# A change to a kernel

A Trainium2 kernel in raw Bass. Each change is traced through the code before it is run; then its result is given, and at the end why.

## The inputs

From the reference program:

~~~python
D_MODEL = 1024
BATCH = 1
SEQ = 512
DEPTH = 2
DEC_BATCH = 8
DEC_SEQ = 16
PAST_LEN = 512
CHUNK = 64
MIX_WIDTH = D_MODEL
RET_HEADS = 4
RET_HEAD_DIM = 64
RET_WIDTH = RET_HEADS * RET_HEAD_DIM
FOX_HEADS = 8
FOX_HEAD_DIM = 64
FOX_WIDTH = FOX_HEADS * FOX_HEAD_DIM
CONV_DIM = MIX_WIDTH - RET_WIDTH - FOX_WIDTH
CONV_W = 3
FFN_CONV_W = 3
D_FF = 256 * ((8 * D_MODEL // 3 + 255) // 256)
FOX_QBLOCK = 128
ROPE_BASE = 10000.0
NORM_EPS = 1e-6
PROJ_SIZES = (RET_WIDTH,) * 4 + (FOX_WIDTH,) * 3 + (FOX_HEADS,) + (CONV_DIM,) * 3
PROJ_DIM = sum(PROJ_SIZES)
kernel_name = "hybrid_streaming_retention_fox_conv"
_drawn_inputs = setup_inputs
def setup_inputs(seed: int = 0) -> dict:
    key = jax.random.key(seed)
    ks = jax.random.split(key, 24)
    f32 = jnp.float32
    nrm = lambda k, shape, sc: jax.random.normal(k, shape, f32) * sc
    return {
        "x_prompt": nrm(ks[0], (BATCH, SEQ, D_MODEL), 1.0),
        "x_sample": nrm(ks[1], (DEC_BATCH, DEC_SEQ, D_MODEL), 1.0),
        "cache_fox_k": nrm(ks[2], (DEPTH, DEC_BATCH, PAST_LEN, FOX_HEADS, FOX_HEAD_DIM), 1.0),
        "cache_fox_v": nrm(ks[3], (DEPTH, DEC_BATCH, PAST_LEN, FOX_HEADS, FOX_HEAD_DIM), 1.0),
        "cache_fox_logf": jax.nn.log_sigmoid(jax.random.uniform(ks[4], (DEPTH, DEC_BATCH, PAST_LEN, FOX_HEADS), f32, 1.0, 6.0)),
        "state_ret": nrm(ks[5], (DEPTH, DEC_BATCH, RET_HEADS, RET_HEAD_DIM, RET_HEAD_DIM), 0.3),
        "state_conv": nrm(ks[6], (DEPTH, DEC_BATCH, CONV_W - 1, CONV_DIM), 1.0),
        "state_ffn_conv": nrm(ks[7], (DEPTH, DEC_BATCH, FFN_CONV_W - 1, D_FF), 1.0),
        "norm_mix": 1.0 + nrm(ks[8], (DEPTH, D_MODEL), 0.02),
        "w_in": nrm(ks[9], (DEPTH, D_MODEL, PROJ_DIM), D_MODEL ** -0.5),
        "ret_gn_gain": 1.0 + nrm(ks[10], (DEPTH, RET_WIDTH), 0.02),
        "fox_q_gain": 1.0 + nrm(ks[11], (DEPTH, FOX_HEADS, FOX_HEAD_DIM), 0.02),
        "fox_k_gain": 1.0 + nrm(ks[12], (DEPTH, FOX_HEADS, FOX_HEAD_DIM), 0.02),
        "fox_f_bias": jax.random.uniform(ks[13], (DEPTH, FOX_HEADS), f32, 1.0, 6.0),
        "conv_w": nrm(ks[14], (DEPTH, CONV_W, CONV_DIM), CONV_W ** -0.5),
        "w_out": nrm(ks[15], (DEPTH, MIX_WIDTH, D_MODEL), MIX_WIDTH ** -0.5),
        "norm_ffn": 1.0 + nrm(ks[16], (DEPTH, D_MODEL), 0.02),
        "w_gate": nrm(ks[17], (DEPTH, D_MODEL, D_FF), D_MODEL ** -0.5),
        "w_up": nrm(ks[18], (DEPTH, D_MODEL, D_FF), D_MODEL ** -0.5),
        "ffn_conv_w": nrm(ks[19], (DEPTH, FFN_CONV_W, D_FF), FFN_CONV_W ** -0.5),
        "w_down": nrm(ks[20], (DEPTH, D_FF, D_MODEL), D_FF ** -0.5),
    }
def setup_inputs(seed=0):
    import zlib
    import numpy as np
    out = dict(_drawn_inputs(seed))
    spreads = {}
    factors = {'ret_gn_gain': 6.532, 'fox_q_gain': 8.0, 'fox_k_gain': 2.873}
    for name, (base, spread) in spreads.items():
        noise = np.random.default_rng([zlib.crc32(name.encode()), seed]).standard_normal(out[name].shape)
        drawn = base * np.exp(spread * noise) if base else spread * noise
        out[name] = __import__('jax').numpy.asarray(drawn.astype(out[name].dtype))
    for name, factor in factors.items():
        out[name] = (out[name] * factor).astype(out[name].dtype)
    return out
~~~

## The kernel

This version passes the check below. Parts that the changes do not touch are left out, as marked.

~~~python
from contextlib import ExitStack
import numpy as np
import concourse.bass as bass
from concourse import mybir
F32 = mybir.dt.float32
F32R = mybir.dt.float32r
BF16 = mybir.dt.bfloat16
ACT = mybir.ActivationFunctionType
ALU = mybir.AluOpType
X = mybir.AxisListType.X
P = 128
D = 1024
KT = D // P
SEQ, NB, NS, PAST = 512, 8, 16, 512
NTOK = SEQ + NB * NS
TT = NTOK // P
TP = SEQ // P
TS = TP
DEPTH = 2
RH, HD, FH = 4, 64, 8
# ... lines 21 to 27 left out
HALF = NTOK // 2
# ... lines 29 to 35 left out
XT_PARTS = (0, 1, 2, 4, 6, KT)
# ... lines 37 to 39 left out
FL, CC, CH, CB, WO, G0 = 4, 22, 24, 26, 28, 36
# ... lines 41 to 90 left out
class Banks:
# ... lines 92 to 102 left out
        for _, bank in jobs:
            per[bank] += 1
        self.per = per
        for key, bank in jobs:
# ... lines 107 to 111 left out
        bank, before, per = self.jobs[key]
        v = l * self.n[bank] + (before + 1)
        return v if per is None else v + it * per[bank]
    def bank(self, key):
        return self.jobs[key][0]
# ... lines 117 to 122 left out
    def wait_taken(self, eng, key, l, it=None):
        eng.wait_ge(self.free[self.bank(key)], self.count(key, l, it) + 1)
    def wait_all_taken(self, eng, keys, l):
# ... lines 126 to 263 left out
def gate_tokens(half):
# ... lines 265 to 269 left out
def build(nc, a):
    with ExitStack() as ctx:
        sems = {}
        def sem(name):
            sems[name] = ctx.enter_context(nc.semaphore(name))
            return sems[name]
        bank = [ctx.enter_context(nc.psum_tensor(f"bank{i}", [P, 512], F32)) for i in range(8)]
        B = Banks([sem(f"full{i}") for i in range(8)], [sem(f"free{i}") for i in range(8)])
# ... lines 278 to 334 left out
        (xt, fqT, fkT, fv, h11, h12, guhi, gulo, gact, t2h, t2l, s1, s2) = region(
            [("xt", [P, XT], F32)],
            [("fqT", [P, 4, NTOK], F32), ("fkT", [P, 4, NTOK], F32), ("fv", [P, TT, FW], F32)],
            [("h11", [P, 4, HALF], F32), ("h12", [P, 4, HALF], F32)],
            [("guhi", [P, 2, NTOK], F32R), ("gulo", [P, 2, NTOK], F32R), ("gact", [P, 2, NY], F32),
             ("t2h", [P, 4, HALF], F32R), ("t2l", [P, 4, HALF], F32R), ("s1", [P, 512], F32), ("s2", [P, 512], F32)])
# ... lines 341 to 357 left out
        (upad, ccs, t3h, t3l, kbo, flr, vm, gnd, gnsq, _, roT, lc, lcd, lexp, lcdl) = region(
            [("upad", [P, 2, PADDED], F32), ("ccs", [P, 2, NTOK], F32)],
            [("t3h", [P, 4, HALF], F32R), ("t3l", [P, 4, HALF], F32R)],
# ... lines 361 to 366 left out
        (xn, t1h, t1l, tA, n2, n1, ptr, rso, qw, pf, ps, pTs, ob) = region(
            [("xn", [P, 2, D], F32)],
            [("t1h", [P, 4, HALF], F32R), ("t1l", [P, 4, HALF], F32R)],
# ... lines 370 to 382 left out
        t_full = {"T1": h11, "T2": t2f, "T3": h12, "T4": h21}
        t_hi_lo = {"B11": (hhi[:, 0:4, 0:HALF], hlo[:, 0:4, 0:HALF]), "B21": (hhi[:, 4:8, 0:HALF], hlo[:, 4:8, 0:HALF]),
                   "B22": (hhi[:, 4:8, HALF:], hlo[:, 4:8, HALF:]), "T1": (t1h, t1l), "T2": (t2h, t2l),
                   "T3": (t3h, t3l), "T4": (t4h, t4l)}
        def part(hi, s):
            main, extra = (whi, xhi) if hi else (wlo, xlo)
# ... lines 389 to 391 left out
        def quarter(kind, name):
            j, f = int(name[2]) - 1, int(name[1]) - 1
            s = (LOOP0 + (0 if kind == "g" else 4) + j) % SLOTS
            src = gains[:, :] if kind == "u" and j == 1 else raw[:, s, :]
            return src.rearrange("p (k f c) -> p f k c", k=4, f=2)[:, f]
# ... lines 397 to 438 left out
        h_hi = sem("h_hi")
# ... lines 440 to 467 left out
        fsq = sem("fsq")
        fss = sem("fss")
        frs = sem("frs")
        fn_ready = sem("fn_ready")
        k_stored = [sem(f"k_stored{i}") for i in range(2)]
        stores = sem("stores")
        hist_u = sem("hist_u")
        u_ready = sem("u_ready")
        cat_hi = sem("cat_hi")
        h_full = sem("h_full")
        cat_lo = sem("cat_lo")
        pnorm = sem("pnorm")
        q_ready = sem("q_ready")
        smax = sem("smax")
        u_last = sem("u_last")
        gpad_hist = sem("gpad_hist")
        gconv = sem("gconv")
        gsilu = sem("gsilu")
        gu_hi = sem("gu_hi")
        gu_ready = sem("gu_ready")
# ... lines 488 to 500 left out
        def mark(first, n, key):
            for s_ in range(first, first + n - 1):
                used_index[s_] = len(used_index)
            final[first + n - 1] = key
# ... lines 505 to 508 left out
        for first, k in ((CC, "cc_"), (CH, "ch_"), (CB, "cb_")):
            mark(first, 2, (k, 1, 1))
        for n in range(2):
            mark(WO + 4 * n, 4, ("wo", n, 4))
        mark(G0, 2, ("g", "pro", 1, 1))
        mark(G0 + 2, 2, ("u", "pro", 1, 1))
# ... lines 515 to 559 left out
        def apart(eng):
            eng.sem_inc(parted, 1)
        block = ctx.enter_context(nc.Block())
        def load_x(eng, t):
            src = a["x_prompt"][0, t * P:(t + 1) * P, :] if t < TP else a["x_sample"].rearrange("b s d -> (b s) d")
            eng.dma_start(x[:, t, :], src).then_inc(x_in[t], 16)
        @block.sync
        def _(sp):
            def w_tile(w, l, k, nk, c, n):
                return w[bass.ds(l, 1)].rearrange("o (k p) n -> p (o k) n", p=P)[:, k:k + nk, c:c + n]
            def load(n, l, src, at_event=None):
# ... lines 571 to 575 left out
                apart(sp)
                dst = raw[:, slot(n), 0:width(n)].rearrange("p (k n) -> p k n", k=src.shape[1])
                sp.dma_start(dst, src).then_inc(raw_in[slot(n)], 16)
            def slab_src(n, l):
# ... lines 580 to 588 left out
                if n < G0:
                    c, i = divmod(n - WO, 4)
                    return w_tile(a["w_out"], l, 2 * i, 2, 512 * c, 512)
                w, i = (a["w_gate"], n - G0) if n < G0 + 2 else (a["w_up"], n - G0 - 2)
# ... lines 593 to 612 left out
            def load_xt(i):
                c0, c1 = (KT + NTOK * k if k else 0 for k in XT_PARTS[i:i + 2])
                sp.dma_start(xt[:, c0:c1], a["x_turned"][:, c0:c1]).then_inc(xt_in[i], 16)
# ... lines 616 to 624 left out
            for l in range(DEPTH):
# ... lines 626 to 680 left out
                sp.dma_start(a["s_fox_logf"][bass.ds(l, 1)].rearrange("o b s h -> (o b s) h"),
                             lf[:, TS, :]).then_inc(stores, 16)
# ... lines 683 to 694 left out
                sp.dma_start(a["s_fox_v"][bass.ds(l, 1)].rearrange("o b s h d -> (o b s) (h d)"),
                             fv[:, TS, :]).then_inc(stores, 16)
# ... lines 697 to 768 left out
                def load_up1(it):
                    src = ffn_src(5, it)
                    sp.dma_start(gains[:, :].rearrange("p (k n) -> p k n", k=src.shape[1]), src).then_inc(up1_in, 16)
# ... lines 772 to 805 left out
        def _(pool):
# ... lines 807 to 823 left out
            def norm(which, l):
# ... lines 825 to 829 left out
                for t in range(TT):
                    pool.wait_ge(sumsq, l * (2 * TT) + which * TT + t + 1)
# ... lines 832 to 835 left out
            for l in range(DEPTH):
# ... lines 837 to 852 left out
                apart(pool)
                rsqrt(GV, GQ, GR, TT * RH, 1.0 / HD, gn_r)
                for t in range(TT):
                    pool.wait_ge(fss, l * (2 * TT) + t + 1)
                    apart(pool)
                    rsqrt(FSS[0] + 8 * t, FVAR[0] + 8 * t, FRS[0] + 8 * t, FH, 1.0 / HD, frs, col(FLOOR + t))
                pool.wait_ge(lc_in, l * 64 + 64)
                apart(pool)
# ... lines 861 to 864 left out
                for t in range(TT):
                    pool.wait_ge(fss, l * (2 * TT) + TT + t + 1)
                    apart(pool)
# ... lines 868 to 873 left out
                apart(pool)
# ... lines 875 to 879 left out
                for i in range(4):
                    ft, half = i // 2, i % 2
                    hs = slice(half * HALF, half * HALF + HALF)
# ... lines 883 to 885 left out
                apart(pool)
# ... lines 887 to 893 left out
                for ft in range(2):
                    pool.wait_ge(y_conv, 2 * l + ft + 1)
                    apart(pool)
# ... lines 897 to 900 left out
                def queries(b, u):
                    for par in range(2):
                        dst = qbd[64 * par:64 * par + 64, u, :].rearrange("p (c s) -> p c s", c=4)[:, :, 16 * par:16 * par + 16]
                        src = fqT[64 * par:64 * par + 64, :, SEQ + NS * b:SEQ + NS * b + NS]
                        pool.tensor_copy(dst, src)
# ... lines 906 to 908 left out
                apart(pool)
# ... lines 910 to 913 left out
                for r0 in (0, NB * FH):
                    if r0:
                        pool.drain()
                    for half in range(2):
                        r, c0 = slice(r0, r0 + NB * FH), r0 + 32 * half
                        pool.tensor_copy(heads[half][r, :].rearrange("r (c s) -> r c s", s=NS),
                                         K("ident")[r, c0:c0 + 32].unsqueeze(2).to_broadcast([NB * FH, 32, NS]))
                pool.drain().then_inc(heads_ready, 1)
                pool.wait_ge(bnew_in, (l + 1) * (16 * FH))
                pool.tensor_tensor(bnew[:, :, :], bnew[:, :, :], K("seen").unsqueeze(1).to_broadcast([P, NB, NS]), ALU.add)
                pool.drain().then_inc(bnew_ready, 1)
                B.wait_taken(pool, ("fs", len(fox_units()) - 1, 1), l)
                apart(pool)
                for b in range(NB):
                    if b >= 2:
                        B.wait_full(pool, ("ss", b - 2), l)
                        apart(pool)
# ... lines 931 to 933 left out
                apart(pool)
# ... lines 935 to 949 left out
                def weight_sums(kind, it, before):
                    other = "u" if kind == "g" else "g"
                    for j in range(2):
                        wait_loaded_loop(pool, (0 if kind == "g" else 4) + j, l, it)
                        apart(pool)
                    for name, out, x_, y_, op in (("S1", s1, quarter(kind, "A21"), quarter(kind, "A22"), ALU.add),
                                                  ("S2", s2, by_k(s1[:, :]), quarter(kind, "A11"), ALU.subtract),
                                                  ("S3", s3, quarter(kind, "A11"), quarter(kind, "A21"), ALU.subtract),
                                                  ("S4", s4, quarter(kind, "A12"), by_k(s2[:, :]), ALU.subtract)):
                        if before is not None:
                            wait_lo(pool, wino_event(other, dict(WINO_SUMS)[name]), l, before)
                            apart(pool)
                        pool.tensor_tensor(by_k(out[:, :]), x_, y_, op).then_inc(s_sum, 1)
                        if name in ("S1", "S3"):
                            pool.drain()
                ffn_pads(2)
                weight_sums("g", 0, None)
                pool.wait_ge(tap_first, l * (2 * PAIRS) + 2)
                apart(pool)
                ffn_last(2)
                def ffn_side(it, further):
                    pool.wait_ge(gconv, it * 2 + (l * (2 * PAIRS) + 2))
                    apart(pool)
                    ffn_pads(it * 2 + 4)
                    weight_sums("u", it, it)
                    pool.wait_ge(tap_first, it * 2 + (l * (2 * PAIRS) + 4))
                    apart(pool)
# ... lines 977 to 983 left out
        def _(act):
            split_to = [0]
            def split(n, l):
                wait_loaded(act, n, l)
                if n in (FL, FL + 1):
                    act.activation(forget_part(n), forget_raw(n), ACT.Copy).then_inc(hi_split, 1)
                    return
                act.activation(whi[:, slot(n), 0:width(n)], raw[:, slot(n), 0:width(n)], ACT.Copy).then_inc(hi_split, 1)
# ... lines 992 to 1001 left out
            def part_hi(kind, i, l, it):
                name = WINO[i][1]
                if name in sums:
                    wait_sum(act, kind, name, l, it)
                    src = by_k(sums[name][:, :])
                else:
                    wait_loaded_loop(act, (0 if kind == "g" else 4) + int(name[2]) - 1, l, it)
                    src = quarter(kind, name)
                act.activation(by_k(part(True, wino_block(kind, i))), src, ACT.Copy).then_inc(hi_split, 1)
# ... lines 1011 to 1021 left out
                part_hi("u", i, l, it)
            def down_hi(c, l, it):
                wait_loaded_loop(act, 2 + c, l, it)
                act.activation(whi[:, c, :], raw[:, slot(LOOP0 + 2 + c), :], ACT.Copy).then_inc(hi_split, 1)
            def norm(which, l, splits):
                def rounded(t):
                    for g in range(2):
                        B.wait_full(act, ("hT", which, t, g), l)
# ... lines 1030 to 1042 stand in the diff
                        act.wait_ge(x_done, l * (2 * TT) + (which * TT + TT + t + 1))
# ... lines 1044 to 1060 stand in the diff
                        act.wait_ge(xt_in[XT_PARTS.index(k)], 16)
                    act.activation(hhi[:, k, :], xt[:, KT + NTOK * k:KT + NTOK * (k + 1)], ACT.Copy,
                                   scale=xt[:, k:k + 1]).then_inc(xt_hi, 1)
                hi(0)
                hi(1)
                wait_loaded(act, 0, l)
                act.activation(whi[:, 0, 512:], raw[:, 0, 512:], ACT.Copy).then_inc(hi_split, 1)
                split_to[0] = 1
                upto(1, l)
                hi(2)
                hi(3)
                upto(2, l)
                for k in range(4, KT):
                    hi(k)
# ... lines 1075 to 1086 left out
            def squares_behind(l):
                for t in range(TT):
                    act.wait_ge(x_done, l * (2 * TT) + TT + t + 1)
                    B.wait_full(act, ("hT", 0, TT - 2 + t % 2, 1), l)
# ... lines 1091 to 1104 left out
            for l in range(DEPTH):
                split_to[0] = 0
                def evac(key, out, l, it=None, view=None, scale=1.0):
                    B.wait_full(act, key, l, it)
                    src = bank[B.bank(key)][:, :] if view is None else view(bank[B.bank(key)])
                    act.activation(out, src, ACT.Copy, scale=scale).then_inc(B.free[B.bank(key)], 1)
# ... lines 1111 to 1124 left out
                for half in range(2):
                    evac(("fl", half), flr[:, half * HALF:(half + 1) * HALF], l, view=lambda b: b[:, 0:HALF])
                upto(C0 + 6, l)
                def silu_tile(t):
# ... lines 1129 to 1132 left out
                    act.activation(rv[:, t, :], bk[:, 0:256], ACT.Copy, scale=token_scale(t)).then_inc(B.free[B.bank(("c", 1, t))], 1)
                def turned(name, dst, n, l):
                    for t in range(TT):
                        if name == "rt" and t == TT - 1:
                            for t_ in range(2):
                                silu_tile(t_)
# ... lines 1139 to 1175 left out
                act.activation(ncp[0:FH, :], bank[B.bank("cs")][0:FH, :], ACT.Copy, scale=-1.0).then_inc(B.free[B.bank("cs")], 1)
# ... lines 1177 to 1188 left out
                def tokens_hi(g):
                    w_ = 256 if g < 2 else P
                    B.wait_full(act, ("orT", g), l)
                    act.activation(hhi[:, 0:2, 256 * g:256 * g + w_],
                                   bank[B.bank(("orT", g))][:, :].rearrange("p (r c) -> p r c", r=2)[:, :, 0:w_],
                                   ACT.Copy).then_inc(cat_hi, 1)
                for n in range(NU + 3):
                    if n == 4:
                        B.wait_taken(act, ("cb_", 0, 1), l)
                        B.wait_full(act, ("cb_", 1, 1), l)
                        for ft in range(2):
                            if ft == 1:
                                B.wait_taken(act, ("cb_", 1, 1), l)
                            act.activation(hhi[:, 6 + ft, :], oc[:, ft, :], ACT.Copy).then_inc(cat_hi, 1)
# ... lines 1203 to 1224 left out
                    if n >= 3 and n % 3 == 2:
                        key = ("fo", n // 3 - 1)
                        B.wait_full(act, key, l)
                        act.activation(hhi[:, 1 + n // 3, 0:SEQ], bank[B.bank(key)][:, :], ACT.Copy).then_inc(cat_hi, 1)
                def exps(n):
# ... lines 1230 to 1234 left out
                    c0 = PAST + NS * n
# ... lines 1236 to 1248 left out
                act.activation(hhi[:, 2:6, SEQ:], os_[:, :, :], ACT.Copy).then_inc(cat_hi, 1)
# ... lines 1250 to 1258 left out
                def gate(*parts):
                    for ft, half in parts:
                        key = ("g", "pro", ft, half)
                        B.wait_full(act, key, l)
                        for c0, c1, t0 in gate_pieces(half):
                            src = bank[B.bank(key)][:, c0:c1]
# ... lines 1265 to 1274 left out
                def t_high(i):
                    name = f"T{i}"
                    act.wait_ge(t_sum, l * 4 + i)
                    act.activation(t_hi_lo[name][0][:, :, :], t_full[name][:, :, :], ACT.Copy).then_inc(t_hi, 1)
# ... lines 1279 to 1293 left out
                for i in range(4):
                    if i == 2:
                        wait_used(act, G0 + 2, l)
# ... lines 1297 to 1299 left out
                def copied(kind, name, it):
# ... lines 1301 to 1303 left out
                    for c0, c1, t0 in token_pieces(half):
                        src = bank[B.bank(key)][:, c0:c1]
# ... lines 1306 to 1317 left out
                B.wait_full(act, ("u", "pro", 1, 1), l)
                down_hi(0, l, 0)
                def pair(it, further, first=False):
# ... lines 1321 to 1327 left out
                    act.activation(guhi[:, :, :], gu[:, :, :], ACT.Copy).then_inc(gu_hi, 1)
# ... lines 1329 to 1358 left out
                    else:
# ... lines 1360 to 1365 left out
                        act.activation(guhi[:, 0, 0:HALF], gu[:, 0, 0:HALF], ACT.Copy).then_inc(gu_hi_end, 1)
# ... lines 1367 to 1373 left out
                act.activation(guhi[:, 0, HALF:], gu[:, 0, HALF:], ACT.Copy).then_inc(gu_hi_end, 1)
                act.wait_ge(gu_done, l * PAIRS + PAIRS)
                act.activation(guhi[:, 1, :], gu[:, 1, :], ACT.Copy).then_inc(gu_hi_end, 1)
        @block.vector
        def _(dve):
# ... lines 1379 to 1402 left out
            def part_lo(kind, i, l, it):
# ... lines 1404 to 1406 left out
                src = by_k(sums[name][:, :]) if name in sums else quarter(kind, name)
# ... lines 1408 to 1415 left out
            def norm(which, l, splits, before=lambda t: None):
                def remainder(t):
                    for g in range(2):
                        key = ("hT", which, t, g)
                        dve.wait_ge(h_hi, l * (4 * TT) + which * (2 * TT) + 2 * t + g + 1)
# ... lines 1421 to 1423 left out
                for t in range(TT + 1):
                    if which == 0 or t != TP - 1:
                        before(t)
                    if t < TT:
                        if t == 0:
                            dve.wait_ge(gains_in, 16 * (2 * l + which))
                        if which == 0:
                            if t >= 2:
                                B.wait_full(dve, ("hT", which, t - 2, 1), l)
                            dve.tensor_tensor(xn[:, t % 2, :], x[:, t, :], gains[:, :], ALU.mult).then_inc(xn_ready, 1)
                        else:
                            dve.wait_ge(rstd, l * (2 * TT) + which * TT + t + 1)
# ... lines 1436 to 1449 left out
            def add_last(t, l, columns=(0, 1)):
                for c in columns:
                    key = ("d", "end", c, t)
                    B.wait_full(dve, key, l)
                    dve.tensor_tensor(x[:, t, 512 * c:512 * c + 512], x[:, t, 512 * c:512 * c + 512],
                                      bank[B.bank(key)][:, :], ALU.add).then_inc(B.free[B.bank(key)], 1)
# ... lines 1456 to 1478 left out
            for l in range(DEPTH):
# ... lines 1480 to 1495 left out
                for t in range(TT):
# ... lines 1497 to 1520 left out
                    dve.tensor_tensor(nv[:, :, 1, :], tav[:, :, 1, :], tb[:, :, 1, :], ALU.add).then_inc(rot_ready, 1)
# ... lines 1522 to 1543 left out
                B.wait_taken(dve, ("c", 1, TS), l)
# ... lines 1545 to 1562 left out
                dve.tensor_tensor(pst[:, :, :].rearrange("p c n -> p (c n)"), st[:, 2, :], chunk_of[3],
                                  ALU.add).then_inc(B.free[B.bank("rst")], 1)
# ... lines 1565 to 1580 left out
                for hp in range(2):
                    key = f"rds{hp}"
                    dve.scalar_tensor_tensor(out=s0[:, hp, :], in0=s0[:, hp, :], scalar=K("g16")[:, hp:hp + 1],
                                             in1=bank[B.bank(key)][:, :], op0=ALU.mult,
                                             op1=ALU.add).then_inc(B.free[B.bank(key)], 1)
# ... lines 1586 to 1610 left out
                dve.tensor_reduce(col(GV, 20), gnsq[:, :, :], X, ALU.add).then_inc(gn_v, 1)
# ... lines 1612 to 1618 left out
                for c in (2, 3):
# ... lines 1620 to 1623 left out
                    for t in range(TT + 1):
                        if t < TT:
                            dve.wait_ge(fsq, l * (2 * TT) + i * TT + t + 1)
                            dve.tensor_reduce(col(FSS[i] + 8 * t, 8), heads(tA[:, t % 2, :]), X, ALU.add).then_inc(fss, 1)
# ... lines 1628 to 1650 left out
                    if c == 2:
# ... lines 1652 to 1657 left out
                        dve.tensor_scalar(u_, e, 1.0, None, ALU.add).then_inc(fl_z, 1)
# ... lines 1659 to 1698 left out
                def mul_bank(out_of, key, other):
                    ft, half = key[-2:]
                    for c0, c1, t0 in token_pieces(half):
                        src = bank[B.bank(key)][:, c0:c1]
# ... lines 1703 to 1805 left out
                def maxima(n):
# ... lines 1807 to 1814 left out
                    c0 = PAST + NS * n
                    dve.tensor_tensor_reduce(out=ps[:, n % 2, c0:c0 + NS], in0=bank[B.bank(("sn", n))][:, 0:NS], in1=bnew[:, n, :],
                                             scale=-1.0, scalar=HUGE, op0=ALU.add, op1=ALU.min,
# ... lines 1818 to 1823 left out
                def turned_rows(n):
# ... lines 1825 to 1830 left out
                    for b, c0 in out_rows(n):
                        for par in range(2):
                            src = bk[64 * par:64 * par + 64, c0:c0 + P].rearrange("p (c s) -> p c s", c=4)
                            ins = dve.tensor_copy(os_[64 * par:64 * par + 64, :, NS * b:NS * b + NS],
                                                  src[:, :, 16 * par:16 * par + 16])
                    ins.then_inc(B.free[B.bank(key)], 1)
                def scaled(n):
                    o = SB + 8 * (n % 3)
                    dve.wait_ge(sexp, l * NB + n + 1)
                    dve.tensor_tensor(col(o + 5), col(o + 3), col(o + 4), ALU.add)
# ... lines 1841 to 1866 left out
                def add(key, c, t, it=None):
                    B.wait_full(dve, key, l, it)
                    dve.tensor_tensor(x[:, t, 512 * c:512 * c + 512], x[:, t, 512 * c:512 * c + 512],
                                      bank[B.bank(key)][:, :], ALU.add).then_inc(B.free[B.bank(key)], 1)
                upto(WO + 5, l)
                for t in range(TT):
                    add(("wo", 0, t), 0, t)
                    if t == 1:
                        upto(WO + 6, l)
                upto(WO + 7, l)
                upto(G0, l)
                def complete(t):
# ... lines 1879 to 1887 stand in the diff
                    lo(lo_[:, :, :], t_full[f"T{i}"][:, :, :], hi[:, :, :]).then_inc(t_lo, 1)
                def other_taps(ft, nth_):
                    dve.wait_ge(tap_first, nth_ * 2 + (l * 2 * PAIRS + ft + 1))
                    for j in (1, 2):
                        ins = dve.scalar_tensor_tensor(out=gact[:, ft, :], in0=gpad[:, ft, j:j + NY], scalar=ftap[:, ft, j:j + 1],
                                                       in1=gact[:, ft, :], op0=ALU.mult, op1=ALU.add)
                        if j == 1:
                            dve.drain()
# ... lines 1896 to 1905 stand in the diff
                upto(G0 + 3, l)
                dve.tensor_tensor(h12[:, :, :], h22[:, :, :], h12[:, :, :], ALU.subtract).then_inc(t_sum, 1)
                dve.drain()
                dve.tensor_tensor(h21[:, :, :], h21[:, :, :], t2f[:, :, :], ALU.subtract).then_inc(t_sum, 1)
                t_low(1)
                for i in range(2):
                    part_lo("g", i, l, 0)
# ... lines 1913 to 1924 left out
                for i in range(4):
                    key = ("u", "pro", i // 2, i % 2)
# ... lines 1927 to 1930 left out
                def added(kind, name, it):
# ... lines 1932 to 1935 left out
                    for c0, c1, t0 in token_pieces(half):
                        src = bank[B.bank(key)][:, c0:c1]
                        t1 = None if t0 is None else t0 + c1 - c0
                        out = out_of(ft, t0, t1)
                        ins = dve.tensor_tensor(out, out, by_batch(src) if t0 is None else src, ALU.add)
                    ins.then_inc(B.free[B.bank(key)], 1)
                def first_sums(l):
                    def down_add(n):
                        add(("d", "loop", n // TT, n % TT), n // TT, n % TT, 0)
# ... lines 1945 to 1968 left out
                def turn_sums(it):
                    def down_add(n):
                        add(("d", "loop", n // TT, n % TT), n // TT, n % TT, it)
# ... lines 1972 to 1993 left out
                def pair(it, further, first=False):
                    def down_add(n):
                        add(("d", "loop", n // TT, n % TT), n // TT, n % TT, it)
                    if first:
# ... lines 1998 to 2016 left out
                    if not further:
                        dve.drain()
                        dve.wait_ge(gsilu, it * 2 + (l * (2 * PAIRS) + 4))
                        times(0, 0, HALF).then_inc(gu_first, 1)
# ... lines 2021 to 2025 left out
                    if not further:
                        dve.wait_ge(gu_hi_end, l * 3 + 1)
                        lo(gulo[:, 0, 0:HALF], gu[:, 0, 0:HALF], guhi[:, 0, 0:HALF]).then_inc(gu_half, 1)
# ... lines 2029 to 2032 left out
                    if further:
                        dve.wait_ge(gsilu, it * 2 + (l * (2 * PAIRS) + 4))
                        times(0, 0, SEQ)
                        times(1, HALF, SEQ)
                        times(0, None, None)
                    else:
                        times(0, HALF, SEQ)
                        times(0, None, None).then_inc(gu_mid, 1)
                        times(1, HALF, SEQ)
# ... lines 2042 to 2045 left out
                    dve.tensor_tensor(gu[:, 1, 0:HALF], bank[B.bank(key)][:, 0:HALF], gact[:, 1, 0:HALF],
# ... lines 2047 to 2050 left out
                pair(0, True, first=True)
# ... lines 2052 to 2055 left out
                lo(gulo[:, 0, HALF:], gu[:, 0, HALF:], guhi[:, 0, HALF:]).then_inc(gu_half, 1)
# ... lines 2057 to 2063 left out
        def _(pe):
# ... lines 2065 to 2076 left out
            def wait_h(which, l, t):
                for g in range(2):
                    B.wait_taken(pe, ("hT", which, t, g), l)
            def tm_slab(n, i, last_, acts, nk, kbase, keys, l, tiles=range(TT)):
                ready(n, l)
                s_ = slot(n)
                hi, lo_ = acts
                for t in tiles:
                    out = bank[B.bank(keys[t])][:, :]
                    if i == 0:
                        B.wait_room(pe, keys[t], l)
                    for k in range(nk):
                        ts = slice(t * P, t * P + P)
                        ins = mm3(out, hi[:, kbase + k, ts], lo_[:, kbase + k, ts], whi[:, s_, 512 * k:512 * k + 512],
                                  wlo[:, s_, 512 * k:512 * k + 512], i == 0 and k == 0, last_ and k == nk - 1)
                    if last_:
# ... lines 2093 to 2099 stand in the diff
                    for key in keys:
                        ft, half = key[-2:]
                        ts = tokens(half)
# ... lines 2103 to 2113 stand in the diff
            def transposes(key, parts, l, it=None):
                B.wait_room(pe, key, l, it)
                if parts[0][1].shape[0] < P:
                    apart(pe)
                for dst, src in parts:
                    ins = pe.transpose(dst, src, ident[0:src.shape[0], 0:src.shape[0]])
                fill(ins, key)
# ... lines 2121 to 2128 stand in the diff
                        transposes(key, [(bk[:, k * P:k * P + P], xn[:, t % 2, (4 * g + k) * P:(4 * g + k + 1) * P])
                                         for k in range(4)], l)
                    after(t)
            def turn(name, src, t, l):
                key = (name, t)
                bk = bank[B.bank(key)]
                transposes(key, [(bk[:, k * P:k * P + P], src[:, k * P:k * P + P]) for k in range(4)], l)
            def down_part(t, k, l):
# ... lines 2137 to 2140 left out
                ts, ws = slice(t * P, t * P + P), slice(512 * k, 512 * k + 512)
# ... lines 2142 to 2145 left out
            def down_end(t, l, columns=(0, 1)):
                for c in columns:
                    tm_slab(DLAST + c, 0, True, (guhi, gulo), 2, 0, [("d", "end", c, t_) for t_ in range(TT)], l, tiles=[t])
            def chunk0(i, l, tiles=range(TT)):
                tm_slab(i, i, i == 3, (hhi, hlo), 2, 2 * i, [("c", 0, t) for t in range(TT)], l, tiles=tiles)
            def chunk(c, l, name, ready_):
                for i, t0, t1, t in CHUNK_PARTS:
                    tm_slab(C0 + 4 * c + i, i, i == 3, (hhi, hlo), 2, 2 * i, [("c", c, t_) for t_ in range(TT)], l,
# ... lines 2154 to 2161 left out
            for l in range(DEPTH):
                def slab_by_row():
                    tiles = [(bank[B.bank(("c", 0, t))][:, :], slice(t * P, t * P + P)) for t in range(TT)]
# ... lines 2165 to 2187 left out
                def first_slabs(t):
                    if t < 2:
                        down_end(3 + t, l - 1)
                    if t == 2:
                        for t_ in range(2):
                            wait_h(0, l, t_)
# ... lines 2194 to 2212 left out
                for half in range(2):
                    key = ("fl", half)
                    B.wait_room(pe, key, l)
                    ts = slice(half * HALF, half * HALF + HALF)
                    for k in range(KT):
                        r = slice(32 * (k % 4), 32 * (k % 4) + 32)
                        moving = ([xt[:, KT + NTOK * k + half * HALF:KT + NTOK * k + half * HALF + HALF]] if l == 0
                                  else [h_[:, k, ts].bitcast(F32) for h_ in (hhi, hlo)])
                        for i, h_ in enumerate(moving):
                            ins = mm(bank[B.bank(key)][r, 0:HALF], wfl[:, FH * k:FH * k + 32], h_, k < 4 and i == 0,
# ... lines 2223 to 2327 left out
                for hp in range(2):
                    for b in range(NB):
                        c0 = hp * P + b * NS
# ... lines 2331 to 2396 left out
                for n in range(NU + 3):
                    if n < NU:
# ... lines 2399 to 2402 left out
                        for i, (qb, o, N) in enumerate(fox_offsets(qbs)):
                            for par in range(2):
                                r = slice(64 * par, 64 * par + 64)
# ... lines 2406 to 2418 left out
                    if 2 <= n < NU + 2:
# ... lines 2420 to 2422 left out
                        for i in range(nb):
# ... lines 2424 to 2426 left out
                            transposes(key, [(bk[:, j * P:(j + 1) * P], pf[:, m % 3, par, k * P:(k + 1) * P])
                                             for j, (par, k) in enumerate(blocks)], l)
# ... lines 2429 to 2447 left out
                def turned(n):
# ... lines 2449 to 2457 left out
                    parts = [(bk[:, 0:P], ps[:, w, 512:640])] if n <= NB else []
                    for b, c0 in out_rows(n):
                        B.wait_taken(pe, ("so", b), l)
                        parts.append((bk[:, c0:c0 + P], ob[:, b % 2, :]))
                    transposes(key, parts, l)
                def values(n):
# ... lines 2464 to 2469 left out
                    for k in range(5):
                        for p_ in range(4):
                            c = slice(p_ * P, (p_ + 1) * P)
                            ins = mm(bank[B.bank(key)][32 * p_:32 * p_ + 32, 0:P],
                                     pTs[:, w, k * P + 32 * p_:k * P + 32 * p_ + 32],
                                     vcache[V_HOME[n - 1]][:, k, c] if k < 4 else fv[:, TS, c], k == 0, k == 4)
# ... lines 2476 to 2499 left out
                pe.wait_ge(cat_lo, l * CATS + CATS)
                for n in range(SLOTS):
                    out_slab(n, l, [TS])
                for n in range(SLOTS, 6):
                    out_slab(n, l)
                def out_end(t):
                    for n in (6, 7):
# ... lines 2507 to 2514 stand in the diff
                    if t == 2:
# ... lines 2516 to 2529 stand in the diff
                        key = (kind, "loop", name)
                        if tokens in t_full:
                            pe.wait_ge(t_lo, l * 4 + int(tokens[1]))
                        wait_lo(pe, wino_event(kind, i), l, it)
                        B.wait_room(pe, key, l, it)
                        out = bank[B.bank(key)][:, 0:HALF]
                        s_ = wino_block(kind, i)
                        hi, lo_ = t_hi_lo[tokens]
                        for k in range(4):
                            ws = slice(P * k, P * k + P)
                            ins = mm3(out, part(True, s_)[:, ws], part(False, s_)[:, ws], hi[:, k, :], lo_[:, k, :],
                                      k == 0 and name[1] == "1", k == 3)
                        fill(ins, key)
                def down(it):
                    pe.wait_ge(gu_ready, it + (l * PAIRS + 1))
                    for c in range(2):
                        wait_lo(pe, 7 + c, l, it)
                        for t in range(TT):
                            key = ("d", "loop", c, t)
                            B.wait_room(pe, key, l, it)
                            ts = slice(t * P, t * P + P)
# ... lines 2551 to 2583 left out
def kernel(**inputs):
# ... lines 2585 to 2590 left out
    keys = np.asarray(inputs["cache_fox_k"]).reshape(DEPTH * NB, P, 4, FH // 2, 2 * HD)
    arrays["cache_fox_k"] = np.ascontiguousarray(keys.transpose(0, 4, 3, 2, 1)).reshape(DEPTH * NB, P, FH // 2, PAST)
# ... lines 2593 to 2596 left out
    tokens = np.concatenate([np.asarray(inputs["x_prompt"]).reshape(SEQ, D), np.asarray(inputs["x_sample"]).reshape(NB * NS, D)], 0)
    first_gain = np.asarray(inputs["norm_mix"])[0].reshape(KT, P).T
    arrays["x_turned"] = np.concatenate([first_gain, tokens.T.reshape(KT, P, NTOK).transpose(1, 0, 2).reshape(P, KT * NTOK)], 1)
    arrays.update(c_tables=c_tables, c_decay=c_decay, c_masks=c_masks.astype(ml_dtypes.bfloat16))
# ... lines 2601 to 2609 left out
    for name, c0, c1 in (("conv", 0, CW), ("ffn", CW, CW + DFF)):
        out["p_" + name] = np.ascontiguousarray(rows[:, 0:2, c0:c1]).reshape(DEPTH, 1, 2, c1 - c0)
        out["s_" + name] = np.ascontiguousarray(rows[:, 2:, c0:c1]).reshape(DEPTH, NB, 2, c1 - c0)
    return tuple(out[name] for name in RESULTS)
~~~

## The check

Each version is built for the chip and then run in the instruction-level simulator with its race detector on. The run must end, and the outputs must be finite and agree with the reference within bounds. A version can fail by a data race, a semaphore race, a deadlock, NaN or inf, wrong values, a read of memory that it has not written, or a refusal by the build. The simulator fills memory that was never written with NaN and refuses most reads of bytes that still belong to an earlier tile. The race detector takes semaphore waits and drains, with what follows from them, as order. Queue order serves between TensorE's matmuls and transposes, except in the row-tile case below; on another engine it does not order a compute instruction's write after an earlier compute instruction's read, whatever the distance. It also counts as data races, when nothing orders them, two engines on one PSUM bank and 32-partition quadrant, reads included; two matmuls from different row tiles of one tiling mode into one bank and quadrant; and two Pool instructions in which different Q7 cores both read or both write the same 16 partitions, the cores being counted from each operand's start partition. A wait on an engine's compute instruction covers its earlier compute instructions. Most reads of SBUF or PSUM bytes last written under another tensor's name are refused, padding included.

## Change 1, to the kernel above

~~~diff
--- before.py
+++ after.py
@@ -1030,13 +1030,14 @@
                         act.activation(hhi[:, 4 * g:4 * g + 4, t * P:(t + 1) * P],
                                        bank[B.bank(("hT", which, t, g))][:, :].rearrange("p (k n) -> p k n", k=4),
                                        ACT.Copy).then_inc(h_hi, 1)
-                def second_half(t):
-                    c0 = max(HALF - t * P, 0)
-                    for g, out in enumerate((h12, h22)):
-                        B.wait_taken(act, ("hT", which, t, g), l)
-                        ins = act.activation(out[:, :, t * P + c0 - HALF:(t + 1) * P - HALF],
-                                             bank[B.bank(("hT", which, t, g))][:, :].rearrange("p (k n) -> p k n", k=4)[:, :, c0:],
-                                             ACT.Copy)
+                def unsplit(t):
+                    cut = min(max(HALF - t * P, 0), P)
+                    for g, (first, second) in enumerate(((h11, h12), (h21, h22))):
+                        src = bank[B.bank(("hT", which, t, g))][:, :].rearrange("p (k n) -> p k n", k=4)
+                        if cut > 0:
+                            ins = act.activation(first[:, :, t * P:t * P + cut], src[:, :, 0:cut], ACT.Copy)
+                        if cut < P:
+                            ins = act.activation(second[:, :, t * P + cut - HALF:(t + 1) * P - HALF], src[:, :, cut:], ACT.Copy)
                     ins.then_inc(h_full, 1)
                 for t in range(TT + 1):
                     if t < TT and which == 1:
@@ -1044,17 +1045,17 @@
                         if t >= 2:
                             B.wait_full(act, ("hT", which, t - 2, 1), l)
                         act.activation(xn[:, t % 2, 512:], x[:, t, 512:], ACT.Square, accum_out=col(SS + t)).then_inc(sumsq, 1)
-                    if t == TP - 1 and t in splits:
+                    if which == 1 and 2 <= t < TT:
+                        unsplit(t - 2)
+                    if which == 1 and t == TP - 1:
                         upto(splits[t], l)
                     if t > 0:
                         rounded(t - 1)
-                    if which == 1 and t == TT - 1:
-                        second_half(2)
-                    if t > TP - 1 and t in splits:
+                    if t in splits and (which == 0 or t > TP - 1):
                         upto(splits[t], l)
                     if which == 1 and t == TT:
                         for t_ in (3, 4):
-                            second_half(t_)
+                            unsplit(t_)
             def turned_tokens(l):
                 def hi(k):
                     if k in XT_PARTS:
@@ -1879,9 +1880,6 @@
                     for t_ in (0, 1) if t == 0 else range(t + 1, min(t + 2, TT)):
                         add(("wo", 1, t_), 1, t_)
                         dve.drain().then_inc(x_done, 1)
-                def whole(out, b):
-                    hi, lo_ = t_hi_lo[b]
-                    return dve.tensor_tensor(out[:, :, :], hi.bitcast(F32), lo_.bitcast(F32), ALU.add)
                 def t_low(i):
                     dve.wait_ge(t_hi, l * 4 + i)
                     hi, lo_ = t_hi_lo[f"T{i}"]
@@ -1896,10 +1894,7 @@
                     ins.then_inc(gconv, 1)
                 norm(1, l, {3: G0 + 1, 5: G0 + 2}, complete)
                 dve.drain()
-                whole(h11, "B11")
-                whole(h21, "B21")
-                dve.wait_ge(h_full, l * 3 + 3)
-                dve.drain()
+                dve.wait_ge(h_full, l * TT + TT)
                 dve.tensor_tensor(h11[:, :, :], h12[:, :, :], h11[:, :, :], ALU.subtract).then_inc(t_sum, 1)
                 dve.drain()
                 dve.tensor_tensor(t2f[:, :, :], h22[:, :, :], h11[:, :, :], ALU.subtract).then_inc(t_sum, 1)
@@ -2093,7 +2088,7 @@
                         fill(ins, keys[t])
                 if not last_ and t == TT - 1:
                     ins.then_inc(slab_used, 1)
-            def fm_job(n0, keys, l, parts=(0, 1), tokens=lambda half: slice(half * HALF, half * HALF + HALF)):
+            def fm_job(n0, keys, l, parts=(0, 1), ks=range(4), tokens=lambda half: slice(half * HALF, half * HALF + HALF)):
                 for i in parts:
                     ready(n0 + i, l)
                     s_ = slot(n0 + i)
@@ -2103,11 +2098,11 @@
                         out = bank[B.bank(key)][:, 0:ts.stop - ts.start]
                         if i == 0:
                             B.wait_room(pe, key, l)
-                        for k in range(4):
+                        for k in ks:
                             ws = slice(256 * k + P * ft, 256 * k + P * ft + P)
                             ins = mm3(out, whi[:, s_, ws], wlo[:, s_, ws], hhi[:, 4 * i + k, ts], hlo[:, 4 * i + k, ts],
                                       i == 0 and k == 0, i == 1 and k == 3)
-                        if i == 1:
+                        if i == 1 and ks[-1] == 3:
                             fill(ins, key)
                     if i == 0 and keys[-1][-2:] == (1, 1):
                         ins.then_inc(slab_used, 1)
@@ -2121,8 +2116,8 @@
             def norm(which, l, after):
                 for t in range(TT):
                     pe.wait_ge(xn_ready, l * (2 * TT) + which * TT + t + 1)
-                    if which == 1 and t == 4:
-                        pe.wait_ge(h_full, l * 3 + 1)
+                    if which == 1 and t >= 2:
+                        pe.wait_ge(h_full, l * TT + t - 1)
                     for g in range(2):
                         key = ("hT", which, t, g)
                         bk = bank[B.bank(key)]
@@ -2507,8 +2502,8 @@
                         out_slab(n, l, [t])
                 for t in range(3):
                     out_end(t)
-                def gate_part(i, half, fts=(0, 1)):
-                    fm_job(G0, [("g", "pro", ft, half) for ft in fts], l, parts=(i,), tokens=gate_tokens)
+                def gate_part(i, half, fts=(0, 1), ks=range(4)):
+                    fm_job(G0, [("g", "pro", ft, half) for ft in fts], l, parts=(i,), ks=ks, tokens=gate_tokens)
                 def behind(t):
                     if t < 2:
                         out_end(3 + t)
@@ -2516,14 +2511,17 @@
                         for t_ in range(2):
                             wait_h(1, l, t_)
                         gate_part(0, 0)
-                    if t >= TP - 1:
-                        gate_part(1, 0, (t - (TP - 1),))
+                    if t == TP - 1:
+                        gate_part(1, 0, (0,), range(2))
+                    if t == TS:
+                        gate_part(1, 0, (0,), range(2, 4))
+                        gate_part(1, 0, (1,))
                 norm(1, l, behind)
                 for t in (2, TP - 1, TS):
                     wait_h(1, l, t)
                 for i in range(2):
                     gate_part(i, 1)
-                pe.wait_ge(h_full, l * 3 + 3)
+                pe.wait_ge(h_full, l * TT + TT)
                 fm_job(G0 + 2, [("u", "pro", i // 2, i % 2) for i in range(4)], l)
                 def products(kind, it):
                     for i, (name, _, tokens) in enumerate(WINO):
~~~

### Trace

**Step 1. The diff, hunk by hunk.**
- ACT `norm`: `second_half` becomes `unsplit(t)`. It reads both `("hT", which, t, g)` banks, writes h11/h12 and h21/h22, increments `h_full` once, and contains no `B.wait_taken`.
- ACT loop: `unsplit(t - 2)` runs at trips 2 to 4 and `unsplit(3)`, `unsplit(4)` at trip 5; the `upto` conditions are regrouped.
- DVE: `whole` is deleted, with the two sums into h11 and h21 and one drain; the wait becomes `h_full >= l * TT + TT`.
- PE `fm_job`: new `ks`; `fill` only if `ks[-1] == 3`.
- PE `norm`: waits for `h_full >= l * TT + t - 1` from t = 2.
- PE `behind`: the ft 0 job of `gate_part(1, 0)` is split over t = 3 and t = 4; the later `h_full` wait becomes `l * TT + TT`.

**Step 2. Indices of `unsplit`.** HALF is 320 and P is 128.
- t = 0: `cut` = min(320, 128) = 128, so `first[0:128]` is written and no second copy is made.
- t = 2: `cut` = 64; `first[256:320]` takes source columns 0:64, and `second[0:64]` takes 64:128.
- t = 3: `cut` = 0; `second[64:192]`.
- t = 4: `second[192:320]`.

All four outputs are filled exactly. `ins` is always bound. ACT may read PSUM and write SBUF in F32, so the operands are legal.

**Step 3. `h_full` counts.** There are five increments per layer, one per `unsplit`, all from ACT. PE's transposes at t = 2, 3, 4 wait for l·5 + 1, + 2, + 3, which are the completions of `unsplit(0)`, `(1)`, `(2)`. DVE and the later PE wait ask for l·5 + 5. For l = 1 these are 6, 7, 8 and 10. No printed wait keeps the factor 3.

**Step 4. Can the new PE waits cycle?** PE at t = 2 needs `unsplit(0)`, in ACT trip 2. That trip waits for the `x_done` of token tile 2, `complete(1)` on DVE, which adds `("wo", 1, 2)`, and `out_end(2)` precedes `norm` on PE. It also waits for `("hT", 1, 0, 1)` to be full, which PE did at t = 0. For t = 3 and t = 4 the output products come from `behind(0)` and `behind(1)`, again earlier on PE.

At t = 3 `gate_part(1, 0, (0,), range(2))` needs slab G0 + 1. By the split table shown for DVE, ACT splits it in trip 3 after `unsplit(1)`, which needs only t = 1's transposes. No cycle appears. The place of `complete(3)` is left out.

**Step 5. The split gate job.** At t = 3 the job runs i = 1, k = 0, 1 with ft 0; the `mm3` end flag `i == 1 and k == 3` is false, and `ks[-1]` is 1, so `fill` is skipped. At t = 4 k = 2, 3 follow, the last one ends the group and `fill` fires once. The start flag `i == 0 and k == 0` came from `gate_part(0, 0)`. `B.wait_room` is called for i == 0 only, and `slab_used` also belongs to i == 0. The accumulation stays whole if the transposes between use another bank; the bank table is left out, but the passing code also ran transposes between the two parts of this group.

**Step 6. Earlier owners of the outputs.** h11 and h12 share the place of `fqT` (4 · 640 elements against 2 · 4 · 320). Readers of `fqT` are Pool's `queries` and PE's attention. ACT first writes h11 in trip 2, after an `x_done` that follows the output products. Those products follow the attention on PE, and the attention consumes what `queries` made. That is an ordered chain. The neighbours of h21 are left out; the drain that increments `x_done` covers DVE's earlier work.

**Step 7. The removed wait.** The old copy had `B.wait_taken(act, ("hT", which, t, g), l)`, which waits for the bank to be freed. Who frees it? After `dve.wait_ge(h_hi, ...)`, DVE's `remainder(t)` forms the low part; its three remaining lines are left out. The evidence is that the low part needs the unrounded value, which exists only in the bank, and that PE's `wait_h`, the same `wait_taken`, is what admits matmuls that use hlo. So the free increment is DVE's read of this bank. Does another line now order that read with `unsplit`?

**Step 8. Last trip, t = 5 = TT.** ACT issues `rounded(4)`: two copies from banks `("hT", 1, 4, 0)` and `(…, 1)`, each incrementing `h_hi`. Then `upto(splits[5])` splits weight slabs, and `unsplit(3)` and `unsplit(4)` follow, the latter reading those same two banks.

DVE's `remainder(4)` may start on g = 0 once the first `h_hi` arrives, and on g = 1 after the second. From there ACT waits for nothing that `remainder(4)` produces: the weight split uses loaded slabs and freed slots, and the PE uses that free those slots precede the tile 4 transposes or do not need hlo of tile 4. In the other direction, DVE first waits for `h_full` after `norm`, behind `remainder(4)`. Both engines read one bank on all four quadrants with no order between the reads.

**Step 9. A middle trip, t = 2.** ACT waits for the `x_done` of tile 2 and for `("hT", 1, 0, 1)` full, runs the Square, then `unsplit(0)`. The `x_done` comes from `complete(1)`, called as `before(1)` at the top of DVE's trip 1. By the loop's shape of TT + 1 trips, `remainder(0)` falls later in that trip, though its call is left out. The drain in `complete(1)` would then not cover it. The full semaphore is PE's and says nothing of DVE's `remainder(0)`. The same overlap is open here.

**Step 10. Does read against read matter?** The Trainium skill's PSUM page says that ScalarE and VectorE reads of one bank and quadrant at once raise `PSUM_COLLISION` and mostly return wrong data, reads against reads included. The check counts them as a data race as well. PE's new `h_full` waits protect the bank only from being overwritten, not from a second reader.

**Step 11. The rest.** h11 now holds the unrounded value instead of hi + lo, which does no harm to accuracy. The DVE drain after its `h_full` wait is not needed for ACT's writes, since the semaphore orders them. For `which == 0` an `upto` at trip 3 would move behind `rounded(2)`; the tables for that call are left out.

**Step 12. Weighing.** The counts, indices and accumulation close. The open place is the bank shared by `unsplit` on ACT and `remainder` on DVE, whose only ordering line was the deleted `wait_taken`. Tile 4 is the clearest case, and tile 0 would meet it first. The forecast is a data race in the form of a PSUM bank conflict. The remaining doubt is the unseen body of `remainder`.

Verdict before the run: it fails with a data race (chance of passing: 6 in 100).

### Result

The version failed with a data race.

~~~text
PsumBankConflict: PSUM bank conflict (core 0): DVE READ(bank4) and the earlier Activation READ(bank4) both use PSUM bank 4, partitions 0-31, and nothing orders them: the earlier instruction is Activation instruction #205 and engine DVE is only synchronized with Activation instructions through #202.
Prior Instruction I-2167 : ACT Activation out=[dt.float32@h11_92_set:[[1280, 128], [320, 4], [1, 128]]] in=[dt.float32@bank4_set:[[512, 128], [1, 512]], 0, 1, 0] func=ActivationFunctionType.Copy 
Current Instruction I-4118 : DVE TensorTensor wait:S[h_hi]>=11 out=[dt.float32r@hlo_60_set:[[5120, 128], [640, 4], [1, 128]]] in=[dt.float32@bank4_set:[[512, 128], [1, 512]], dt.float32@hhi_59_set:[[5120, 128], [640, 4], [1, 128]]] op=AluOpType.subtract  update:S[free4]++1
  Fil
~~~

## Trying a fix

Steps 7 and 9 found this: `h_hi` >= 11 is `remainder(0)`, g = 0, whose update is `free4`; Activation #205, writing h11, is `unsplit(0)`, beyond DVE's #202. The deleted `B.wait_taken` must return inside `unsplit`, covering every tile. The message's end is cut.

~~~diff
--- before.py
+++ after.py
@@ -1034,4 +1034,5 @@
                     cut = min(max(HALF - t * P, 0), P)
                     for g, (first, second) in enumerate(((h11, h12), (h21, h22))):
+                        B.wait_taken(act, ("hT", which, t, g), l)
                         src = bank[B.bank(("hT", which, t, g))][:, :].rearrange("p (k n) -> p k n", k=4)
                         if cut > 0:
~~~

Each `unsplit` read now follows DVE's freeing read, while PE's `h_full` waits hold back the transposes that reuse the bank. The new risk is a cycle: `unsplit(t - 2)` needs `remainder(t - 2)`, likely in DVE trip t - 1, whose rstd and `h_hi` come from earlier ACT work. That closes without a cycle. Earlier owners of h21 and h22, in left-out lines, remain the larger doubt. Chance of passing: 82 in 100.

The patched version passed the check.

The pass confirms that with `B.wait_taken` in `unsplit` the bank conflict is gone and no cycle arises; it was not run on a chip. The patch cures the fault: it puts each of `unsplit`'s reads after DVE's read of the same bank and leaves the rest of the change as it was. "must return inside `unsplit`" is too strong: `unsplit(t)` before `rounded(t)`, with its full waits moved up, would also order the reads, untested. DVE's trip order was a guess at left-out lines.

## Why change 1 failed

The rule is in the check and in the message, and the Trainium skill's PSUM page agrees: ScalarE and VectorE reads of one bank and quadrant at once raise `PSUM_COLLISION` and mostly return wrong data, so a run on the chip would go wrong whenever the two overlap (not run). Before the change, tiles 0 and 1 had no second ACT read, since `whole` used SBUF; tiles 2 to 4 had `B.wait_taken`.

The trace in hindsight. Step 9 decided it: "The same overlap is open here" for tile 0, and step 10 supplied the rule.

Step 4 is incomplete where it says that `unsplit(1)` "needs only t = 1's transposes": its bank reads do, but in ACT's queue it also stands behind trip 3's wait for the `x_done` of tile 3.

Steps 7 and 9 inferred DVE's bank read and its place from left-out lines; the message confirms the read, the free increment and the missing order. Step 8's tile 4 case rests on unseen slots and stays open, because the patched version puts the wait before every tile's copies and so tests no tile alone.

To carry over. When a change makes one engine read a PSUM bank again, look for what orders that read and the other engine's read of the same bank and quadrant, whichever of them comes first; a semaphore saying only that the bank is full does not order two readers.
